# A change to a kernel

A Trainium2 kernel in raw Bass. Each change is traced through the code before it is run; then its result is given, and at the end why.

## The inputs

From the reference program:

~~~python
D_MODEL = 1024
BATCH = 1
SEQ = 256
DEPTH = 1
D_MIX = D_MODEL
CONV_WIDTH = D_MIX // 2
CONV_GROUPS = 8
CONV_K = 3
DN_WIDTH = D_MIX - CONV_WIDTH
DN_HEADS = 4
DN_HEAD_DIM = DN_WIDTH // DN_HEADS
DN_CONV_K = 4
DN_CHUNK = 64
IN_COLS = 3 * CONV_WIDTH + 4 * DN_WIDTH + 2 * DN_HEADS
MEM_LEN = 256
X_HEADS = 4
X_HEAD_DIM = D_MODEL // X_HEADS
PEER_HEADS = 8
PEER_KEYS = 128
PEER_EXPERTS = PEER_KEYS * PEER_KEYS
PEER_TOPK = 16
PEER_QDIM = 128
PEER_HALF = PEER_QDIM // 2
PEER_BLOCK = 128
EPS = 1e-6
DEPTH_2 = 2
GRID_W = 64
CTX_LEN = 256
N_MIXERS = 4
MIX_CONV = 0
MIX_POOL = 1
MIX_MLA = 2
MIX_CHUNK = 3
BRANCH = D_MODEL
CONV_WIDTH_2 = 31
POOL_WINDOWS = (2, 4, 8, 16)
POOL_GROUP = BRANCH // len(POOL_WINDOWS)
MLA_HEADS = D_MODEL // 128
MLA_NOPE = 128
MLA_ROPE = 64
MLA_V = 128
MLA_Q_RANK = 3 * D_MODEL // 8
MLA_KV_RANK = D_MODEL // 4
MLA_KVC = MLA_KV_RANK + MLA_ROPE
MLA_SCALE = (MLA_NOPE + MLA_ROPE) ** -0.5
ROPE_THETA = 10000.0
Q_BLOCK = 128
CHUNK = 128
def setup_inputs(seed=0):
    out = dict(first_inputs(seed))
    for name, value in second_inputs(seed + 1).items():
        if name != "x":
            out[name + "_2"] = value
    return out
def setup_inputs(seed=0):
    import zlib
    import numpy as np
    out = dict(_drawn_inputs(seed))
    spreads = {}
    factors = {'dn_norm': 5.277,
     'norm_x': 8.0,
     'norm_mem': 8.0,
     'norm_ffn': 15.006,
     'norm_final': 2.884,
     'norm_g_2': 3.661,
     'b_mod_2': 6.945,
     'cv_db_2': 8.0,
     'cv_ln_g_2': 7.356,
     'cv_ln_b_2': 33.805,
     'pl_scale_2': 6.447}
    for name, (base, spread) in spreads.items():
        noise = np.random.default_rng([zlib.crc32(name.encode()), seed]).standard_normal(out[name].shape)
        drawn = base * np.exp(spread * noise) if base else spread * noise
        out[name] = jnp.asarray(drawn.astype(out[name].dtype))
    for name, factor in factors.items():
        out[name] = (out[name] * factor).astype(out[name].dtype)
    return out
~~~

## The kernel

This version passes the check below. Parts that the changes do not touch are left out, as marked.

~~~python
from contextlib import ExitStack
import concourse.bass as bass
from concourse import mybir
F32 = mybir.dt.float32
U32 = mybir.dt.uint32
ALU = mybir.AluOpType
ACT = mybir.ActivationFunctionType
AX_X = mybir.AxisListType.X
P = 128
D = 1024
S = 256
KB = D // P
TT = S // P
# ... lines 14 to 18 left out
LOWEST = -3.0e38
COLS = {}
_n = 0
# ... lines 22 to 28 stand in the diff
CONST = {}
_n = 0
for _name, _w in (("ones", P), ("eps", 1), ("one", 1), ("iota16", 16), ("ident", P), ("upto", P), ("whole", P),
# ... lines 32 to 34 left out
NCONST = _n
NCONST_KEPT = CONST["count_inv"][0]
# ... lines 37 to 45 left out
LOADS = [(t, u) for t in range(TT) for u in CHAIN_UNITS[t]] + [(2, u) for u in LAST_UNITS]
# ... lines 47 to 52 left out
PAIRS = [(t, f"{u}{h}") for t in range(TT) for u in CHAIN_UNITS[t] for h in (("a", "b") if u.startswith("mem") else ("",))]
# ... lines 54 to 63 left out
for _i, _n in enumerate([f"{u}{g}" for u in ("c", "h", "z") for g in range(4)]
                        + [f"{u}{h}{g}" for u in ("mem_k0", "mem_k1", "mem_v0") for h in "ab" for g in range(4)]):
    FILLS[0].setdefault(FILL_FROM + _i // 2, []).append((_n[:-1], int(_n[-1])))
for _i, _n in enumerate([f"mem_v1{h}{g}" for h in "ab" for g in range(4)]):
    FILLS[0].setdefault(35 + _i // 2, []).append((_n[:-1], int(_n[-1])))
for _i, _n in enumerate([f"{u}{g}" for u in ("c", "h", "z") for g in range(4)]):
# ... lines 70 to 79 stand in the diff
               + ["intraT", "u", "wT"])
TILES = []
for _t in range(TT):
# ... lines 83 to 89 left out
G = 32
GROUPS = S // G
ROUNDS = 2 * GROUPS
# ... lines 93 to 97 left out
PER_TILE = SLOTS // TT
AUX = ["rep0.0", "rep0.1"]
for _q in range(GROUPS):
    AUX += ([f"back{_q - 1}"] if _q else []) + (["h3.0"] if _q == GROUPS // 2 else [])
    AUX += [f"rep{_q + 1}.{i}" for i in range(2)] if _q + 1 < GROUPS else []
AUX += [f"back{GROUPS - 1}", "h3.1"]
# ... lines 104 to 113 left out
for _s in range(64, 64 + 48):
    ROUTE_STEPS[_s] = [(10 + (_s - 64) // 8, 2 * ((_s - 64) % 8) + i) for i in range(2)]
CHAIN_STEPS = 53
# ... lines 117 to 123 stand in the diff
        sems = {}
        def sem(name):
            if name not in sems:
                sems[name] = ctx.enter_context(nc.semaphore(name))
            return sems[name]
        hA = sb("hA", [P, KB, S])
        xn = sb("xn", [P, KB, S])
        rinv = sb("rinv", [P, 1, S])
        wring = sb("wring", [P, W_SLOTS, KB, 512])
        cols = sb("cols", [P, NCOLS])
        const = sb("const", [P, NCONST_KEPT])
        small_w = sb("small_w", [P, KB, 8])
        modc = sb("modc", [P, 48])
        gmod = sb("gmod", [P, 2, KB])
# ... lines 138 to 144 stand in the diff
        hc_halo = sb("hc_halo", [P, 4, 2])
        dots = sb("dots", [P, 2, BATCH])
        gel = sb("gel", [P, 2, BATCH])
        arena = sb("arena", [P, 34308])
        ps = ctx.enter_context(nc.psum_tensor("ps", [P, 8, 512], F32))
        def col(name, i=0, n=1):
            return cols[:, COLS[name][0] + i:COLS[name][0] + i + n]
        def cst(name):
            return const[:, CONST[name][0]:CONST[name][0] + CONST[name][1]]
        ident, ones = cst("ident"), cst("ones")
        def area(first, n):
            return arena[:, first:first + n]
        def blocks(ap, b):
            return ap.rearrange("p (b t) -> p b t", b=b)
        def heads(first):
            return blocks(area(first, 512), NH)
        def flat(ap):
            return ap.rearrange("p a b -> p (a b)")
        def tokens(t):
            return slice(t * P, (t + 1) * P)
# ... lines 165 to 171 stand in the diff
        aq = blocks(area(R, 1024), KB)
# ... lines 173 to 178 stand in the diff
        qkv = blocks(area(M, 1536), 12)
        sq = blocks(area(M, 1024), KB)
        zT, oT = blocks(area(M, 512), 4), blocks(area(M + 1024, 512), 4)
        qkv_pad = area(M + 1536, 12 * 131).rearrange("p (b t) -> p b t", b=12)
        yT = blocks(area(M + 1536, 1024), KB)
        hc_pad = area(M + 2560, 4 * 130).rearrange("p (b t) -> p b t", b=4)
        M2 = M + 1536 + 12 * 131
        bT = blocks(area(M2, 512), 4)
        S_st = blocks(area(M2 + 512, 512), NH)
        norm2 = area(M2 + 1024, 1024)
        cT, o_norm = blocks(norm2[:, 0:512], 4), norm2[:, 512:1024]
        h3s = norm2[:, 0:512].rearrange("p (t i n) -> p t i n", t=2, i=2)
        M3 = M2 + 2048
        mem_kT = blocks(area(M3, 2048), KB)
        mem_v = area(M3 + 2048, 2048).rearrange("p (m n) -> p m n", m=2)
# ... lines 194 to 200 stand in the diff
        diag = area(M5 + 1888, 128).rearrange("p (s j b) -> p s j b", s=2, j=BATCH)
        hot = spare[:, 0:512].rearrange("p (s j a) -> p s j a", s=2, j=TOPK)
        cand, scr = spare[:, 0:256], spare[:, 256:512]
# ... lines 204 to 211 left out
        hB = blocks(area(12288, 2048), KB)
        ypad = area(0, 8 * 286).rearrange("p (b t) -> p b t", b=KB)
        sgb = blocks(area(2304, 512), 2)
        odd_taps = area(2816, S)
        products = [area(3072 + S * i, S) for i in range(PRODUCTS)]
        yc, gT, ycn = (blocks(area(5120 + 2048 * i, 2048), KB) for i in range(3))
        vpad = area(14336, 8 * 272).rearrange("p (b t) -> p b t", b=KB)
        win = [area(16512 + 544 * i, 544).rearrange("p (b t) -> p b t", b=2) for i in range(4)]
        pooled = blocks(area(18944, 2048), KB)
        count_inv = area(20992, 1024)
        sq_all = blocks(area(M3, 2048), KB)
        rms, root1, both = (area(M3 + 2048 + S * i, S).unsqueeze(1) for i in range(3))
        counts = {}
        def post(ins, name):
            counts[name] = counts.get(name, 0) + 1
            ins.then_inc(sem(name), 1)
            return counts[name]
        def signal(eng, name, n=1):
            counts[name] = counts.get(name, 0) + n
            eng.sem_inc(sem(name), n)
        def did(eng, ins, name):
            n = post(ins, name)
            eng.wait_ge(sem(name), n)
            return n
        def need(eng, name, n=1):
            eng.wait_ge(sem(name), n)
        def tile_bank(name):
            return 4 + TILE_NO[name] % TILE_BANKS
        def tile_ps(name):
            return ps[:, tile_bank(name), :]
        def tile_heads(name):
            return blocks(tile_ps(name), NH)
# ... lines 244 to 250 left out
        def pair_ps(t, name):
            return ps[:, PAIR_NO[t, name] % PAIR_BANKS, :]
# ... lines 253 to 258 left out
        def last_ps(p):
            return ps[:, p % LAST_BANKS, :]
# ... lines 261 to 265 left out
        aux_ps = ps[:, 2, :]
# ... lines 267 to 270 left out
            eng.wait_ge(sem("aux_free"), AUX_NO[name] + 1)
        def acc_ps(q):
            return ps[:, 7 if q % 2 else 3, 0:256]
# ... lines 274 to 283 stand in the diff
                if (t, u) == (2, "cv_ab2"):
                    sp.wait_ge(sem("chain_done"), TT)
                    sp.dma_start(count_inv, const_d[:, NCONST_KEPT:]).then_inc(sem("count_in"), 16)
                    sp.wait_ge(sem("row_free6"), GATHERS // RING)
                    sp.wait_ge(sem("row_free7"), GATHERS // RING)
                elif before and before[-1][0] == 2:
                    sp.wait_ge(sem("last_pairs"), FIRST_LAST[before[-1][1]] + LAST_PAIRS[before[-1][1]])
                elif before:
                    b, v = before[-1]
                    sp.wait_ge(sem("pairs"), PAIR_NO[b, v + "b" if v.startswith("mem") else v] + 1)
                if u == "grp":
                    sp.dma_start(wring[:, slot, 0:4, :].rearrange("p k n -> p (k n)"), grp_d).then_inc(sem(f"w_in{slot}"), 16)
                else:
# ... lines 297 to 323 stand in the diff
                    pool.wait_ge(sem("routed"), n // TOPK + 1)
                if n >= RING:
                    pool.wait_ge(sem(f"row_free{b}"), n // RING)
                pool.indirect_dma_start(ring[b], None, uv_d, bass.IndirectOffsetOnAxis(ap=idx[:, n:n + 1], axis=0)
                                        ).then_inc(sem(f"row_in{b}"), 16)
            for i, b in enumerate(CONV_POOL):
                for tap in range(1, CV_TAPS):
# ... lines 331 to 334 left out
                    post(pool.tensor_tensor(yc[:, b], products[(n - 1) % PRODUCTS] if tap == 1 else yc[:, b], products[n % PRODUCTS], ALU.add), "conv_sum")
# ... lines 336 to 338 left out
        def _(pe):
# ... lines 340 to 374 left out
            def quarter(t, name, g):
# ... lines 376 to 379 left out
                if name.startswith("mem_k"):
                    if name == "mem_k0a" and g == 0:
                        need(pe, "mem_n", KB)
                    for k in range(4 * (g % 2), 4 * (g % 2) + 4):
                        j = g // 2
                        mm = pe.matmul(out[:, j * S:(j + 1) * S], lhsT=w[:, k, (2 * half + j) * P:(2 * half + j + 1) * P],
                                       rhs=mem_n[:, k, :], start=(k == 0), stop=(k == KB - 1))
                elif memory:
                    for k in range(2 * g, 2 * g + 2):
                        mm = pe.matmul(out, lhsT=mem_n[:, k, half * P:(half + 1) * P], rhs=w[:, k, :],
                                       start=(k == 0), stop=(k == KB - 1))
                else:
                    for k in range(KB):
                        mm = pe.matmul(out[:, g * P:(g + 1) * P], lhsT=w[:, k, g * P:(g + 1) * P], rhs=xn[:, k, tokens(t)],
# ... lines 394 to 405 stand in the diff
                    o = out[:, h * P:(h + 1) * P]
                    if transpose:
                        mm = pe.transpose(o, lhs(h), ident)
# ... lines 409 to 412 left out
                if AUX_NO[name]:
                    pe.wait_ge(sem("aux_free"), AUX_NO[name])
            def repeated_tokens(q, i):
# ... lines 416 to 422 stand in the diff
                pe.wait_ge(sem("y_tok"), q + 1)
                aux_begin(f"back{q}")
                for i in range(2):
                    mm = pe.transpose(aux_ps[:, i * P:(i + 1) * P], ysb[q % 2][:, i * P:(i + 1) * P], ident)
                post(mm, "aux")
            def h3_sums(t):
                pe.wait_ge(sem("h3_squares"), t + 1)
                aux_begin(f"h3.{t}")
                for i in range(2):
                    for k in range(KB):
                        weight = gain2[:, k:k + 1].broadcast_to([P, P]) if i else ones
                        mm = pe.matmul(aux_ps[:, i * P:(i + 1) * P], lhsT=weight, rhs=sq[:, k, :], start=(k == 0), stop=(k == KB - 1))
                post(mm, "aux")
            def slot(s):
# ... lines 437 to 439 left out
                for j in range(BATCH):
# ... lines 441 to 443 left out
                    for c in range(4):
                        mm = pe.matmul(acc_ps(q)[G * c:G * (c + 1), :], lhsT=diag[:, s % 2, j, :], rhs=ring[b][:, D + 256 * c:D + 256 * (c + 1)],
                                       start=(p == 0 and j == 0), stop=(p == PER_GROUP - 1 and j == BATCH - 1))
                    mm.then_inc(sem(f"row_free{b}"), 1)
                if p == 2 and q:
                    tokens_back(q - 1)
# ... lines 450 to 457 stand in the diff
                def seg(i, h):
                    return qkv[:, 4 * i + h, :]
                def halves(name, first):
# ... lines 461 to 467 left out
                unit(t, "q", x, step, ready=lambda k: need(pe, "xn", 7 * t + 2) if k == 0 else None,
# ... lines 469 to 487 left out
                pe.matmul(out[:, 0:4], lhsT=cst("upto"), rhs=tiny[:, 8], start=True, stop=True)
                post(pe.matmul(out[:, 4:8], lhsT=cst("whole"), rhs=tiny[:, 8], start=True, stop=True), "tiles")
                four(f"gB.{t}", lambda h: tiny[:, 8, h:h + 1].broadcast_to([P, P]), lambda h: cst("upto"))
# ... lines 491 to 590 left out
                unit(t, "xq0", x, step, ready=halves("xn", 7 * t + 3), between=lambda: sum_channels(f"ss_h1.{t}", sq, P, half_squares))
# ... lines 592 to 629 left out
                unit(t, "pq0", x, step, ready=halves("xn", 7 * t + 5), between=lambda: sum_channels(f"ss_h2.{t}", sq, P, half_squares2))
                def key_scores(r):
                    need(pe, "pq", 2 * t + r + 1)
                    pe.wait_ge(sem("keys_in"), 16 * (t + 1))
                    for half in range(2):
                        rows = slice(64 * half, 64 * half + 64)
                        out = tile_begin(f"scores{r}{half}.{t}")
                        for q in range(4):
                            for h in range(4):
                                mm = pe.matmul(out[G * h:G * (h + 1), q * KEYS:(q + 1) * KEYS], lhsT=pq[rows, 4 * r + h, G * q:G * (q + 1)],
                                               rhs=keys[rows, 4 * r + h, :], start=True, stop=True)
# ... lines 641 to 646 stand in the diff
            at = [0]
# ... lines 648 to 665 stand in the diff
                for u, g in FILLS[1].get(at[0], ()):
                    quarter(1, u, g)
                at[0] += 1
            chain(1, beside)
            for s in range(CHAIN_STEPS, SLOTS):
                slot(s)
            tokens_back(GROUPS - 1)
# ... lines 673 to 693 left out
            for i in range(4):
                last_unit(f"cv_ab{i}", xn, ready=(lambda k: need(pe, "shifted", k + 1)) if i == 0 else None)
            last_unit("cv_g0", xn)
# ... lines 697 to 705 left out
            last_unit("cv_g1", xn, between=lambda: mean_of(range(KB - 1)))
# ... lines 707 to 711 left out
            last_unit("pl_v0", xn, ready=lambda k: need(pe, "shifted", KB + k + 1))
            for n in ("pl_v1", "pl_g0", "pl_g1"):
                last_unit(n, xn)
# ... lines 715 to 729 left out
        def _(act):
            def go(ins, name):
                return did(act, ins, name)
# ... lines 733 to 745 left out
            def gate_exp(r):
                act.wait_ge(sem("gate_arg"), r + 1)
                act.activation(gexp, gexp, ACT.Exp, accum_out=gsum).then_inc(sem("gate_exp"), 1)
            def repeated_tokens(q, i):
                aux_ready(act, f"rep{q}.{i}")
                if q >= 2:
                    need(act, "dots", (q - 1) * 2 * TOPK)
                aux_used_wait(act, act.copy(x_rep[q % 2][:, 512 * i:512 * (i + 1)], aux_ps), f"rep{q}.{i}")
                signal(act, "x_rep")
# ... lines 755 to 759 left out
            def h3_squares(t):
                need(act, "h2y", 4 * (t + 1))
                go(act.activation(sq, hA[:, :, tokens(t)], ACT.Square), "h3_squares")
            def h3_copy(t):
                aux_ready(act, f"h3.{t}")
                aux_used_wait(act, act.copy(h3s[:, t].rearrange("p i n -> p (i n)"), aux_ps[:, 0:256]), f"h3.{t}")
                signal(act, "h3_sums")
            def slot(s):
# ... lines 768 to 770 left out
                if p in (11, 13) and q + 1 < GROUPS:
                    repeated_tokens(q + 1, p // 2 - 5)
                if p == 5 and q == GROUPS // 2:
                    h3_squares(0)
                if p == 8 and q == GROUPS // 2:
# ... lines 776 to 784 left out
            def filled(t, u):
                pair_ready(act, t, u)
                if u == "c":
                    pair_used_wait(act, act.copy(cT, blocks(pair_ps(t, u), 4)), t, u)
                    signal(act, "cT")
                elif u == "z":
                    table(False)
                    pair_used_wait(act, act.activation(zT, blocks(pair_ps(t, u), 4), ACT.Silu), t, u)
                    signal(act, "zT")
                elif u.startswith("mem_k"):
                    b = 4 * int(u[5]) + 2 * "ab".index(u[6])
                    pair_used_wait(act, act.copy(mem_kT[:, b:b + 2, :], blocks(pair_ps(t, u), 2)), t, u)
# ... lines 797 to 801 left out
            def chain(t, step):
                h = hA[:, :, tokens(t)]
# ... lines 804 to 807 left out
                    tile_ready(act, f"{name}.{t}")
                    tile_used_wait(act, act.copy(dst, tile_heads(f"{name}.{t}")), f"{name}.{t}")
                    signal(act, done)
# ... lines 811 to 828 stand in the diff
                step()
                def qkv_in(i):
                    u = "qkv"[i]
# ... lines 832 to 834 left out
                    pair_used_wait(act, act.copy(qkv_pad[:, 4 * i:4 * i + 4, 3:3 + P], blocks(pair_ps(t, u), 4)), t, u)
                    signal(act, "qkv_in")
                def qkv_silu(i):
# ... lines 838 to 840 left out
                    go(act.activation(v, v, ACT.Silu), "qkv_act")
                step()
                qkv_in(0)
                if t == 0:
                    tile_ready(act, "ss_mem.0")
                    inverse_root(tile_ps("ss_mem.0")[:, 0:S], norm2[:, 0:S], 1.0 / D, "rinv_mem", "ss_mem.0")
# ... lines 847 to 854 left out
                for i in range(2):
                    if t == 0 and i == 0:
                        need(act, "mem_n", KB)
                    go(act.activation(blocks(norm2[:, 512 * i:512 * (i + 1)], 4), qkv[:, 4 * i:4 * i + 4, :], ACT.Square), "qk_squares")
# ... lines 859 to 865 left out
                go(act.activation(tiny[:, 2], tiny[:, 1], ACT.Exp, scale=-1.0), "act_step")
                go(act.activation(tiny[:, 5], tiny[:, 4], ACT.Exp, scale=-1.0), "act_step")
                if t == 0:
                    go(act.activation(tiny[:, 6], col("a_log", 0, NH), ACT.Exp), "act_step")
                go(act.activation(tiny[:, 5], tiny[:, 5], ACT.Ln, bias=cst("one")), "ln_z")
                pair_ready(act, t, "b")
                pair_used_wait(act, act.copy(bT, blocks(pair_ps(t, "b"), 4)), t, "b")
# ... lines 873 to 880 left out
                go(act.activation(E, E, ACT.Exp, scale=-1.0), "E")
# ... lines 882 to 911 left out
                act.dma_start(keys, keys_d).then_inc(sem("keys_in"), 16)
# ... lines 913 to 925 left out
                inverse_root(tile_ps(f"ss_h1.{t}")[:, 0:P], rinv[:, 0, tokens(t)], 1.0 / D, "rinv", f"ss_h1.{t}")
                step()
                step()
                for g in range(2):
                    step()
                    need(act, "att_max", 2 * t + g + 1)
                    for i in range(2):
                        h_no = 2 * g + i
                        ins = act.activation(prob[:, h_no], tile_ps(f"att_s{g}.{t}")[:, i * S:(i + 1) * S], ACT.Exp,
                                             bias=tiny[:, 14, h_no:h_no + 1], scale=float(S) ** -0.5, accum_out=tiny[:, 15, h_no:h_no + 1])
# ... lines 936 to 961 left out
                inverse_root(tile_ps(f"ss_h2.{t}")[:, 0:P], rinv[:, 0, tokens(t)], 1.0 / D, "rinv", f"ss_h2.{t}")
# ... lines 963 to 969 left out
                    signal(act, "scores")
                step()
                score_copy(0, 0)
# ... lines 973 to 978 stand in the diff
                step()
                score_copy(1, 0)
                step()
                score_copy(1, 1)
            act.dma_start(const[:, 0:CONST_FIRST], const_d[:, 0:CONST_FIRST]).then_inc(sem("const_in"), 16)
            at = [0]
            def fill():
                for u in FILLED[0].get(at[0], ()):
                    if u != "h":
# ... lines 988 to 995 stand in the diff
                for u in FILLED[1].get(at[0], ()):
                    if u != "h":
                        filled(1, u)
                at[0] += 1
            chain(1, beside)
            for s in range(CHAIN_STEPS, SLOTS):
                slot(s)
            tokens_out(GROUPS - 1)
# ... lines 1004 to 1006 left out
            inverse_root(h3s[:, :, 0], rms[:, 0].rearrange("p (t n) -> p t n", t=TT), 1.0 / D, "last_root")
            need(act, "h3_mean", 1)
            inverse_root(both[:, 0], both[:, 0], 1.0 / D, "last_root")
            def shifted(layer):
                for k in range(KB):
                    need(act, "unshifted", KB * layer + k + 1)
                    last = post(act.activation(xn[:, k], xn[:, k], ACT.Identity, bias=modc[:, 24 * layer + k:24 * layer + k + 1]), "shifted")
                need(act, "shifted", last)
            shifted(0)
            def tap_products(i, first, last):
                b = CONV_POOL[i]
                for tap in range(first, last):
# ... lines 1019 to 1022 left out
                    w = col("cv_dw", 8 * tap + b)
                    x = ypad[:, b, tap:tap + S]
                    if tap == 0:
                        post(act.activation(products[n % PRODUCTS], x, ACT.Identity, scale=w, bias=col("cv_db", b)), "product")
                    else:
                        post(act.activation(products[n % PRODUCTS], x, ACT.Copy, scale=w), "product")
# ... lines 1029 to 1033 left out
            def gate_silu(u, i):
                p = FIRST_LAST[u] + i
                last_ready(act, p)
                last_used_wait(act, act.activation(gT[:, 2 * i:2 * i + 2, :], blocks(last_ps(p), 2), ACT.Silu), p)
                signal(act, "gT")
            def sums_root(name, out, done):
                tile_ready(act, name)
                inverse_root(tile_ps(name)[:, 0:S], out, 1.0 / D, done, name)
            table(False)
            go(act.activation(warm[:], cst("one"), ACT.Sigmoid), "warm")
# ... lines 1044 to 1060 left out
            tile_used_wait(act, act.activation(rms[:, 0], tile_ps("mean")[:, 0:S], ACT.Copy, scale=1.0 / D), "mean")
# ... lines 1062 to 1080 left out
            for i in range(4):
                p = FIRST_LAST["pl_v0"] + i
                last_ready(act, p)
                last_used_wait(act, act.copy(vpad[:, 2 * i:2 * i + 2, 8:8 + S], blocks(last_ps(p), 2)), p)
# ... lines 1085 to 1089 left out
        def _(dve):
            V = nc.vector
            def go(ins, name="dve_step"):
                return did(dve, ins, name)
            B4 = [P, 2, TOPK, TOPK]
            def route(step, r):
# ... lines 1096 to 1119 left out
                elif step == 5:
                    so_far()
                    done(V.tensor_copy(topf, topi))
                    done(V.tensor_tensor(cand.rearrange("p (a b) -> p a b", a=TOPK), topv[:, 0].unsqueeze(2).broadcast_to(B4[:1] + B4[2:]),
                                         topv[:, 1].unsqueeze(1).broadcast_to(B4[:1] + B4[2:]), ALU.add))
# ... lines 1125 to 1134 left out
                elif step == 9:
                    so_far()
                    done(V.max_index(posn[:, 8:16], best[:, 8:16], scr))
                    post(V.tensor_tensor(gexp, best, best[:, 0:1].broadcast_to([P, TOPK]), ALU.subtract), "gate_arg")
# ... lines 1139 to 1145 left out
                elif step == 12:
                    so_far()
                    done(V.tensor_tensor(hot, pabf.unsqueeze(3).broadcast_to(B4),
                                         cst("iota16").unsqueeze(1).unsqueeze(1).broadcast_to(B4), ALU.is_equal))
                elif step == 13:
                    so_far()
                    done(V.tensor_tensor(hot, hot, topf.unsqueeze(2).broadcast_to(B4), ALU.mult))
                    dve.wait_ge(sem("gate_exp"), r + 1)
                    done(V.reciprocal(gsum, gsum))
                elif step == 14:
                    so_far()
                    done(V.tensor_reduce(picked, hot, AX_X, ALU.add))
                    done(V.tensor_tensor(gate[:, r * TOPK:(r + 1) * TOPK], gexp, gsum.broadcast_to([P, TOPK]), ALU.mult))
                elif step == 15:
                    so_far()
                    post(V.scalar_tensor_tensor(out=idx[:, r * TOPK:(r + 1) * TOPK], in0=picked[:, 0],
                                                scalar=float(KEYS), in1=picked[:, 1], op0=ALU.mult, op1=ALU.add), "routed")
            def group_done(q):
                aux_ready(dve, f"back{q}")
                h = hA[:, :, G * q:G * (q + 1)].rearrange("p (j i) t -> p i j t", i=2)
                y = aux_ps[:, 0:256].rearrange("p (i j t) -> p i j t", i=2, j=4)
                go(V.tensor_tensor(h[:, 0], y[:, 0], h[:, 0], ALU.add))
# ... lines 1168 to 1175 stand in the diff
                go(V.tensor_tensor(gain2[:], col("norm_final", 0, KB), col("norm_final", 0, KB), ALU.mult), "gain2")
                go(V.tensor_tensor(gain_both[:], col("norm_final", 0, KB), gmod[:, 0], ALU.mult))
            def slot(s):
                q, p = divmod(s, PER_GROUP)
                if p == 0:
                    need(dve, "x_rep", 2 * (q + 1))
                for j in range(BATCH):
                    n = BATCH * s + j
                    b = n % RING
                    dve.wait_ge(sem(f"row_in{b}"), 16 * (n // RING + 1))
                    post(V.tensor_tensor_reduce(out=ring[b][:, 0:D], in0=ring[b][:, 0:D], in1=x_rep[q % 2], scale=1.0, scalar=0.0,
# ... lines 1187 to 1193 stand in the diff
                dve.wait_ge(sem("gelu"), s + 1)
                if p % 8 == 0:
                    dve.wait_ge(sem("route"), counts["route"])
# ... lines 1197 to 1199 left out
                for j in range(BATCH):
                    n = BATCH * s + j
                    post(V.tensor_scalar(diag[:, s % 2, j], cst("stack"), gel[:, s % 2, j:j + 1], gate[:, n:n + 1],
                                         ALU.mult, ALU.mult), "diag")
            def chain(t, step):
                h, x = hA[:, :, tokens(t)], xn[:, :, tokens(t)]
                r = rinv[:, :, tokens(t)]
                def gained(gain, half=None):
                    k = slice(0, KB) if half is None else slice(4 * half, 4 * half + 4)
                    n = k.stop - k.start
                    go(V.tensor_tensor(x[:, k], h[:, k], col(gain, k.start, n).unsqueeze(2).broadcast_to([P, n, P]), ALU.mult), "xn")
                def rooted(u, dst, done):
                    pair_ready(dve, t, u)
                    pair_used_wait(dve, V.tensor_tensor(dst, blocks(pair_ps(t, u), 4), r.broadcast_to([P, 4, P]), ALU.mult), t, u)
                    signal(dve, done)
                def residual(u, half, gain):
                    k = slice(4 * half, 4 * half + 4)
                    pair_ready(dve, t, u)
                    pair_used_wait(dve, V.tensor_tensor(h[:, k], blocks(pair_ps(t, u), 4), h[:, k], ALU.add), t, u)
                    signal(dve, "resid")
                    gained(gain, half)
                if t == 0:
                    go(V.memset(qkv_pad[:, :, 0:3], 0.0), "pads")
                    dve.wait_ge(sem("cols_in"), 16)
                else:
                    go(V.tensor_copy(qkv_pad[:, :, 0:3], qkv_halo[:]), "pads")
                dve.wait_ge(sem(f"x_in{t}"), 16)
# ... lines 1227 to 1229 left out
                go(V.tensor_tensor(x, x, r.broadcast_to([P, KB, P]), ALU.mult), "xn")
                def qkv_conv(i):
                    need(dve, "qkv_in", 3 * t + i + 1)
                    for b in range(4 * i, 4 * i + 4, 4):
                        for tap in range(DN_TAPS):
                            for k in range(b, b + 4):
                                w = col("dn_conv_w", 12 * tap + k)
# ... lines 1237 to 1239 left out
                                else:
                                    need(dve, "dn_tap", last - 3)
                                    last = post(V.scalar_tensor_tensor(out=qkv[:, k], in0=src, scalar=w, in1=qkv[:, k],
                                                                       op0=ALU.mult, op1=ALU.add), "dn_tap")
# ... lines 1244 to 1249 left out
                if t == 0:
                    dve.wait_ge(sem("mem_in"), 16)
# ... lines 1252 to 1263 left out
                tile_used_wait(dve, V.tensor_tensor(tiny[:, 3], lg[:, 4:8], col("dt_bias", 0, NH), ALU.add), f"logits.{t}")
# ... lines 1265 to 1322 left out
                tile_used_wait(dve, V.tensor_tensor(T_T, tile_heads(f"NT.{t}"), mask("ident"), ALU.add), f"NT.{t}")
# ... lines 1324 to 1373 left out
                for c in (2 * t, 2 * t + 1):
# ... lines 1375 to 1387 left out
                    if c < 3:
                        tile_ready(dve, f"dS{c}")
                        if c:
                            tile_used_wait(dve, V.tensor_tensor(S_st, S_aged, tile_heads(f"dS{c}"), ALU.add), f"dS{c}")
# ... lines 1392 to 1399 left out
                go(V.tensor_tensor(zT, zT, blocks(o_norm, 4), ALU.mult))
                go(V.scalar_tensor_tensor(out=yT[:, 4:8], in0=oT, scalar=col("dn_norm"), in1=zT, op0=ALU.mult, op1=ALU.mult), "y_dn")
# ... lines 1402 to 1411 left out
                def att_scaled(g):
# ... lines 1413 to 1415 left out
                    go(V.tensor_tensor(p2, p2, tiny[:, 15, 2 * g:2 * g + 2].unsqueeze(2).broadcast_to([P, 2, S]), ALU.mult), "prob")
# ... lines 1417 to 1431 left out
                    step()
                    residual(f"xo{half}", half, "norm_ffn")
                step()
# ... lines 1435 to 1440 stand in the diff
                    for i in range(TOPK):
                        route(i, 0)
                step()
                step()
                rooted("pq1", pq[:, 4:8], "pq")
                go(V.tensor_tensor(x, x, r.broadcast_to([P, KB, P]), ALU.mult), "xn")
                step()
                step()
                need(dve, "scores", 4 * t + 4)
# ... lines 1450 to 1455 stand in the diff
            def gated_conv(t):
                if t:
                    V.tensor_copy(hc_pad[:, :, 0:2], hc_halo[:]).then_inc(sem("hc_edge"), 1)
# ... lines 1459 to 1463 left out
                pair_used_wait(dve, V.tensor_tensor(hc_pad[:, :, 2:2 + P], blocks(pair_ps(t, "h"), 4), cT, ALU.mult), t, "h")
            chain(0, fill)
            at[0] = 0
            def beside():
                slot(at[0])
                if "h" in FILLED[1].get(at[0], ()):
                    gated_conv(1)
                at[0] += 1
            chain(1, beside)
            for s in range(CHAIN_STEPS, SLOTS):
                slot(s)
            group_done(GROUPS - 1)
            def norm_mod(src, gain, by):
                for k in range(KB):
                    last = post(V.scalar_tensor_tensor(out=xn[:, k], in0=src[:, k], scalar=gain[:, k:k + 1], in1=by,
                                                       op0=ALU.mult, op1=ALU.mult), "unshifted")
                need(dve, "unshifted", last)
            def by_tile(ap):
                return ap.rearrange("p (t n) -> p t n", t=TT)
# ... lines 1483 to 1488 left out
            norm_mod(hA, gain_both, both[:, 0])
            for k in range(KB):
                last = post(V.scalar_tensor_tensor(out=hB[:, k], in0=hA[:, k], scalar=col("norm_final", k), in1=root1[:, 0],
# ... lines 1492 to 1498 left out
            def conv_taps(b, first=0, end=CV_TAPS):
                last = counts.get("tap", 0)
                for tap in range(first, end):
                    w = col("cv_dw", 8 * tap + b)
                    x = ypad[:, b, tap:tap + S]
                    acc = odd_taps if tap % 2 else yc[:, b]
                    if tap == 0:
                        last = post(V.tensor_scalar(acc, x, w, col("cv_db", b), ALU.mult, ALU.add), "tap")
                    elif tap == 1:
                        last = post(V.tensor_scalar(acc, x, w, None, ALU.mult), "tap")
                    else:
                        need(dve, "tap", last - 1)
                        last = post(V.scalar_tensor_tensor(out=acc, in0=x, scalar=w, in1=acc, op0=ALU.mult, op1=ALU.add), "tap")
# ... lines 1512 to 1545 left out
            def gated_residual(unit0, src, dst, layer, name):
                for i in range(4):
                    p = FIRST_LAST[unit0] + i
                    last_ready(dve, p)
                    for j in range(2):
                        k = 2 * i + j
                        ins = V.scalar_tensor_tensor(out=dst[:, k], in0=last_ps(p)[:, j * S:(j + 1) * S],
# ... lines 1553 to 1563 left out
            norm_mod(hA, gmod[:, 1], rms[:, 0])
            dve.wait_ge(sem("count_in"), 16)
            for g in range(4):
# ... lines 1567 to 1569 left out
                for i in range(g + 1):
                    step = 1 << i
                    n -= step
                    go(V.tensor_tensor(win[i][:, :, 0:n], src[:, :, 0:n], src[:, :, step:step + n], ALU.add))
                    src = win[i]
                first = 8 - w // 2
                inv = count_inv[:, g * S:(g + 1) * S].unsqueeze(1).broadcast_to([P, 2, S])
# ... lines 1577 to 1579 left out
            for g in range(4):
# ... lines 1581 to 1583 left out
                for j in range(2):
                    k = 2 * g + j
                    ins = V.scalar_tensor_tensor(out=ycn[:, k], in0=last_ps(p)[:, j * S:(j + 1) * S], scalar=col("pl_scale", k),
# ... lines 1587 to 1592 left out
            gated_residual("pl_out0", hA, hB, 1, "result")
def kernel(**inputs):
    import numpy as np
    import concourse.bacc as bacc
    from concourse.bass_utils import run_bass_kernel_spmd
    a = {n: np.asarray(v) for n, v in inputs.items()}
    f4 = np.float32
    def colmajor(v):
        return np.ascontiguousarray(v.reshape(-1, P).T)
    def to_blocks(x):
        return np.ascontiguousarray(x.T.reshape(-1, P, x.shape[0]).transpose(1, 0, 2))
    def unit(w, c=None):
        return w.reshape(KB, P, 512).transpose(1, 0, 2).reshape(P, KB * 512)
# ... lines 1606 to 1612 left out
        g[f"cv_g{i}"], g[f"cv_out{i}"], g[f"pl_out{i}"] = cv[:, 2048 + 512 * i:2560 + 512 * i], a["cv_w_out_2"][0][:, s], a["pl_w_out_2"][0][:, s]
        g[f"pl_v{i}"], g[f"pl_g{i}"] = pv[:, s], pv[:, 1024 + 512 * i:1536 + 512 * i]
    for i in range(4):
# ... lines 1616 to 1627 stand in the diff
    same = i // CHUNK == j // CHUNK
    const = np.zeros((P, NCONST), f4)
    def put(name, v):
        const[:, CONST[name][0]:CONST[name][0] + CONST[name][1]] = v
# ... lines 1632 to 1639 left out
    t = np.arange(S)
    put("count_inv", np.concatenate([1.0 / (np.clip(t + w - w // 2, 0, S) - np.clip(t - w // 2, 0, S)) for w in (2, 4, 8, 16)]))
    put("iota16", np.arange(16))
    put("stack", np.arange(P)[:, None] % G == np.arange(G)[None, :])
    put("eps", EPS)
# ... lines 1645 to 1651 stand in the diff
        "uv": np.concatenate([a["expert_u"][0], a["expert_v"][0]], axis=1),
    }
    nc = bacc.Bacc("TRN2", target_bir_lowering=False, num_devices=1)
    args = [nc.dram_tensor(f"{n}_dram", v.shape, mybir.dt.from_np(v.dtype), kind="ExternalInput").ap() for n, v in arrays.items()]
    out = nc.dram_tensor("out", (P, KB, S), F32, kind="ExternalOutput").ap()
    build(nc, *args, out)
    r = run_bass_kernel_spmd(nc, [{f"{n}_dram": v for n, v in arrays.items()}], core_ids=[0])
    o = r.results[0]["out"]
    return np.ascontiguousarray(o.transpose(2, 1, 0).reshape(1, S, D))
~~~

## The check

Each version is built for the chip and then run in the instruction-level simulator with its race detector on. The run must end, and the outputs must be finite and agree with the reference within bounds. A version can fail by a data race, a semaphore race, a deadlock, NaN or inf, wrong values, a read of memory that it has not written, or a refusal by the build. The simulator fills memory that was never written with NaN and refuses most reads of bytes that still belong to an earlier tile.

## Change 1, to the kernel above

~~~diff
--- before.py
+++ after.py
@@ -22,7 +22,7 @@
 for _name, _w in (("norm_mix", 8), ("norm_x", 8), ("norm_mem", 8), ("norm_ffn", 8), ("norm_final", 8),
                   ("norm_g0", 8), ("norm_g1", 8), ("conv_w", TAPS * 4), ("dn_conv_w", DN_TAPS * 12),
                   ("dn_norm", 1), ("cv_dw", CV_TAPS * 8), ("cv_db", 8), ("ln_g", 8), ("ln_b", 8),
-                  ("pl_scale", 8), ("b_mod", 48), ("c", 8), ("a_log", 4), ("dt_bias", 4)):
+                  ("pl_scale", 8), ("b_mod", 48), ("a_log", 4), ("dt_bias", 4)):
     COLS[_name] = (_n, _w)
     _n += _w
 NCOLS = _n
@@ -70,10 +70,9 @@
     FILLS[1].setdefault(FILL_FROM + _i, []).append((_n[:-1], int(_n[-1])))
 FILLED = [{s + 1: [u for u, g in f if g == 3] for s, f in FILLS[t].items()} for t in range(TT)]
 MOD_CHUNKS = 24
-MOD_SUMS = 4
-MOD_STEP = {}
-for _i in range(MOD_CHUNKS):
-    MOD_STEP.setdefault(8 + (15 * _i) // 8, []).append(_i)
+MOD_BUFFERS = 4
+MOD_STEP = {**{s: 1 for s in range(12, 26)}, **{s: 2 for s in range(27, 35)}, **{s: 1 for s in range(35, 41)},
+            **{s: 2 for s in range(41, 47)}}
 TILE_BANKS = 3
 CHAIN_TILES = (["logits", "ss_q", "ss_k", "gcum", "gB", "ktok", "vtok", "KK", "QK", "NT"]
                + ["P2", "PT2", "T2", "TT2", "P4", "PT4", "T4", "TT4", "P8", "T8", "TT8", "Y32", "T32", "TT32", "Y64", "TT64"]
@@ -117,7 +116,7 @@
 PRODUCTS = 8
 CONV_POOL = (1, 5)
 CONV_DVE = (0, 2, 3, 4, 6, 7)
-def build(nc, x_t, mem_t, cols_d, const_d, small_d, keys_d, units_d, grp_d, mod_d, uv_d, out_d, dbg=None):
+def build(nc, x_t, mem_t, cols_d, c_d, const_d, small_d, keys_d, units_d, grp_d, mod_d, uv_d, out_d, dbg=None):
     with ExitStack() as ctx:
         def sb(name, shape, dt=F32):
             return ctx.enter_context(nc.sbuf_tensor(name, shape, dt))
@@ -138,7 +137,6 @@
         gain2 = sb("gain2", [P, KB])
         gain_both = sb("gain_both", [P, KB])
         warm = sb("warm", [P, 1])
-        silu_c = sb("silu_c", [P, KB])
         gl = sb("gl", [P, 4, NH])
         tiny = sb("tiny", [P, 16, NH])
         qkv_halo = sb("qkv_halo", [P, 12, 3])
@@ -165,7 +163,7 @@
         ring = [area(2048 * b, 2048) for b in range(6)] + [wring[:, 2, 4 * i:4 * i + 4, :].rearrange("p k n -> p (k n)") for i in range(2)]
         mem_n = blocks(area(0, 2048), KB)
         mem_sq = blocks(area(2048, 2048), KB)
-        mod_w = area(4096, 4096).rearrange("p (s k n) -> p s k n", s=2, k=KB)
+        mod_w = area(4096, 8192).rearrange("p (s b d) -> p s b d", s=MOD_BUFFERS, b=2)
         R = 12288
         kbe, kdec, vbeta, qdec, E, N_, NT, T_, T_T, off32, off64, intra, Y = (heads(R + 512 * i) for i in range(13))
         intraT, u_tok, wT, v_new, S_aged, egB = E, N_, NT, T_, off32, Y
@@ -173,6 +171,7 @@
         prob = area(R + 1024, 1024).rearrange("p (h m) -> p h m", h=NH)
         probT = area(R + 2048, 1024).rearrange("p (h m t) -> p h m t", h=NH, m=2)
         ao = blocks(area(R + 3072, 1024), KB)
+        first_x = blocks(area(R + 1024, 256), KB)
         pq = blocks(area(R + 4096, 1024), KB)
         keys = blocks(area(R + 5120, 1024), PH)
         M = R + 13 * 512
@@ -194,7 +193,7 @@
         M4 = M3 + 4096
         all_scores = area(M4, 2048)
         x_rep = [area(M4 + 2048 + 1024 * i, 1024) for i in range(2)]
-        mod_p = x_rep[1].rearrange("p (s n) -> p s n", s=MOD_SUMS)
+        silu_c = x_rep[1]
         M5 = M4 + 4096
         spare = area(M5, 1376)
         ysb = [area(M5 + 1376 + 256 * i, 256) for i in range(2)]
@@ -274,10 +273,8 @@
         block = ctx.enter_context(nc.Block())
         @block.sync
         def _(sp):
-            for t in range(TT):
-                sp.dma_start(hA[:, :, tokens(t)], x_t[:, :, tokens(t)]).then_inc(sem(f"x_in{t}"), 16)
-                if t == 0:
-                    sp.dma_start(cols[:], cols_d).then_inc(sem("cols_in"), 16)
+            sp.dma_start(hA[:, :, tokens(0)], x_t[:, :, tokens(0)]).then_inc(sem("x_in0"), 16)
+            sp.dma_start(cols[:], cols_d).then_inc(sem("cols_in"), 16)
             for n, (t, u) in enumerate(LOADS):
                 slot = LOAD_SLOT[n]
                 before = [LOADS[i] for i in range(n) if LOAD_SLOT[i] == slot]
@@ -297,27 +294,21 @@
                     a = UNITS.index(u)
                     sp.dma_start(wring[:, slot].rearrange("p k n -> p (k n)"),
                                  units_d[a if a < UNITS.index("grp") else a - 1]).then_inc(sem(f"w_in{slot}"), 16)
+                if n == 0:
+                    sp.dma_start(mem_n, mem_t).then_inc(sem("mem_in"), 16)
+                if n == 2:
+                    sp.dma_start(hA[:, :, tokens(1)], x_t[:, :, tokens(1)]).then_inc(sem("x_in1"), 16)
             for i in range(4):
                 need(sp, "result", 2 * (i + 1))
                 sp.dma_start(out_d[:, 2 * i:2 * i + 2], hB[:, 2 * i:2 * i + 2]).then_inc(sem("stored"), 16)
             sp.wait_ge(sem("stored"), 4 * 16)
         @block.gpsimd
         def _(pool):
-            pool.wait_ge(sem("w_in0"), 16)
-            for i in range(2):
-                pool.dma_start(mod_w[:, i].rearrange("p k n -> p (k n)"), mod_d[i]).then_inc(sem(f"mod_in{i}"), 16)
-            need(pool, "silu_c")
+            pool.wait_ge(sem("w_in1"), 16)
             for i in range(MOD_CHUNKS):
-                w = mod_w[:, i % 2]
-                pool.wait_ge(sem(f"mod_in{i % 2}"), 16 * (i // 2 + 1))
-                did(pool, pool.tensor_tensor(w, w, silu_c[:].unsqueeze(2).broadcast_to([P, KB, 256]), ALU.mult), "pool_step")
-                did(pool, pool.tensor_tensor(w[:, 0:4], w[:, 0:4], w[:, 4:8], ALU.add), "pool_step")
-                did(pool, pool.tensor_tensor(w[:, 0:2], w[:, 0:2], w[:, 2:4], ALU.add), "pool_step")
-                if i >= MOD_SUMS:
-                    need(pool, "mod_sum", i - MOD_SUMS + 1)
-                did(pool, pool.tensor_tensor(mod_p[:, i % MOD_SUMS], w[:, 0], w[:, 1], ALU.add), "mod_part")
-                if i + 2 < MOD_CHUNKS:
-                    pool.dma_start(w.rearrange("p k n -> p (k n)"), mod_d[i + 2]).then_inc(sem(f"mod_in{i % 2}"), 16)
+                if i >= MOD_BUFFERS:
+                    pool.wait_ge(sem("mod_dot"), 2 * (i - MOD_BUFFERS + 1))
+                pool.dma_start(mod_w[:, i % MOD_BUFFERS].rearrange("p b d -> p (b d)"), mod_d[i]).then_inc(sem(f"mod_in{i % MOD_BUFFERS}"), 16)
             for n in range(GATHERS):
                 b = n % RING
                 if n % TOPK == 0:
@@ -394,12 +385,6 @@
                                        start=(k == 0), stop=(k == KB - 1))
                 if g == 3:
                     post(mm, "pairs")
-            def mod_chunk(i):
-                need(pe, "mod_part", i + 1)
-                for j in range(2):
-                    mm = pe.matmul(ps[:, 7, 2 * i + j:2 * i + j + 1], lhsT=mod_p[:, i % MOD_SUMS, j * P:(j + 1) * P], rhs=cst("one"),
-                                   start=True, stop=True)
-                post(mm, "mod_sum")
             def four(name, lhs, rhs, transpose=False):
                 out = tile_begin(name)
                 for h in range(NH):
@@ -416,7 +401,8 @@
                 aux_begin(f"rep{q}.{i}")
                 for j in range(4):
                     for c in range(4):
-                        mm = pe.matmul(aux_ps[G * c:G * (c + 1), j * P:(j + 1) * P], lhsT=xn[:, 4 * i + j, G * q:G * (q + 1)],
+                        mm = pe.matmul(aux_ps[G * c:G * (c + 1), j * P:(j + 1) * P],
+                                       lhsT=xn[:, 4 * i + j, G * q:G * (q + 1)] if q else first_x[:, 4 * i + j, :],
                                        rhs=ident, start=True, stop=True)
                 post(mm, "aux")
             def tokens_back(q):
@@ -450,8 +436,8 @@
                 if p == 7 and q == GROUPS // 2:
                     h3_sums(0)
                 if p in (10, 12) and q + 1 < GROUPS:
-                    if p == 10 and q + 1 == GROUPS // 2:
-                        need(pe, "xn", 14)
+                    if p == 10 and (q == 0 or q + 1 == GROUPS // 2):
+                        need(pe, "xn", 14 if q else 7)
                     repeated_tokens(q + 1, p // 2 - 5)
             def chain(t, step):
                 x = xn[:, :, tokens(t)]
@@ -641,6 +627,10 @@
                         post(mm, "tiles")
                         step()
                 key_scores(0)
+                if t == 0:
+                    need(pe, "first_x", 1)
+                    for i in range(2):
+                        repeated_tokens(0, i)
                 unit(t, "pq1", x, step)
                 key_scores(1)
             pe.wait_ge(sem("const_in"), 16)
@@ -648,18 +638,9 @@
             def fill():
                 for u, g in FILLS[0].get(at[0], ()):
                     quarter(0, u, g)
-                for i in MOD_STEP.get(at[0], ()):
-                    mod_chunk(i)
                 at[0] += 1
             chain(0, fill)
             assert at[0] == CHAIN_STEPS
-            for s, chunks in MOD_STEP.items():
-                if s >= CHAIN_STEPS:
-                    for i in chunks:
-                        mod_chunk(i)
-            need(pe, "xn", 7)
-            for i in range(2):
-                repeated_tokens(0, i)
             at[0] = 0
             def beside():
                 slot(at[0])
@@ -811,18 +792,18 @@
                 act.wait_ge(sem(f"x_in{t}"), 16)
                 go(act.activation(sq, h, ACT.Square), "squares")
                 if t == 0:
-                    act.dma_start(mem_n, mem_t).then_inc(sem("mem_in"), 16)
                     act.dma_start(small_w[:], small_d).then_inc(sem("small_in"), 16)
                     act.dma_start(const[:, CONST_FIRST:], const_d[:, CONST_FIRST:NCONST_KEPT]).then_inc(sem("const2_in"), 16)
+                    act.dma_start(silu_c, c_d).then_inc(sem("c_in"), 16)
                     act.wait_ge(sem("const_in"), 16)
                     table(True)
                 step()
                 tile_ready(act, f"ss_x.{t}")
                 inverse_root(tile_ps(f"ss_x.{t}")[:, 0:P], rinv[:, 0, tokens(t)], 1.0 / D, "rinv", f"ss_x.{t}")
                 if t == 0:
-                    act.wait_ge(sem("cols_in"), 16)
+                    act.wait_ge(sem("c_in"), 16)
                     table(False)
-                    go(act.activation(silu_c[:], col("c", 0, KB), ACT.Silu), "silu_c")
+                    go(act.activation(silu_c, silu_c, ACT.Silu), "silu_c")
                     act.wait_ge(sem("mem_in"), 16)
                     go(act.activation(mem_sq, mem_n, ACT.Square), "mem_squares")
                     table(True)
@@ -973,6 +954,8 @@
                 step()
                 score_copy(0, 1)
                 if t == 0:
+                    for i in range(2):
+                        repeated_tokens(0, i)
                     gate_exp(0)
                 step()
                 step()
@@ -988,8 +971,6 @@
                         filled(0, u)
                 at[0] += 1
             chain(0, fill)
-            for i in range(2):
-                repeated_tokens(0, i)
             at[0] = 0
             def beside():
                 slot(at[0])
@@ -1168,8 +1149,8 @@
                 aux_used_wait(dve, V.tensor_tensor(h[:, 1], y[:, 1], h[:, 1], ALU.add), f"back{q}")
                 signal(dve, "h2y")
             def modulation():
-                dve.wait_ge(sem("mod_sum"), MOD_CHUNKS)
-                go(V.tensor_tensor(modc[:], ps[:, 7, 0:48], col("b_mod", 0, 48), ALU.add), "mod_read")
+                dve.wait_ge(sem("mod_dot"), 2 * MOD_CHUNKS)
+                go(V.tensor_tensor(modc[:], modc[:], col("b_mod", 0, 48), ALU.add), "mod_read")
                 for layer in range(2):
                     go(V.scalar_tensor_tensor(out=gmod[:, layer], in0=modc[:, 24 * layer + 8:24 * layer + 16], scalar=1.0,
                                               in1=col(f"norm_g{layer}", 0, KB), op0=ALU.add, op1=ALU.mult))
@@ -1187,7 +1168,7 @@
                                                 op0=ALU.mult, op1=ALU.add, accum_out=dots[:, s % 2, j:j + 1]), "dots")
                 for r, i in ROUTE_STEPS[s]:
                     route(i, r)
-                if s == 4:
+                if s == 0:
                     modulation()
                 if p == 3 and q:
                     group_done(q - 1)
@@ -1435,6 +1416,8 @@
                 step()
                 need(dve, "rinv", 3 * t + 3)
                 rooted("pq0", pq[:, 0:4], "pq")
+                if t == 0:
+                    go(V.tensor_tensor(first_x, x[:, :, 0:G], r[:, :, 0:G].broadcast_to([P, KB, G]), ALU.mult), "first_x")
                 step()
                 step()
                 if t == 0:
@@ -1450,6 +1433,14 @@
                 signal(dve, "chain_done")
             at = [0]
             def fill():
+                for m in range(counts.get("mod_dot", 0), counts.get("mod_dot", 0) + MOD_STEP.get(at[0], 0)):
+                    i = m // 2
+                    if m == 0:
+                        need(dve, "silu_c", 1)
+                    dve.wait_ge(sem(f"mod_in{i % MOD_BUFFERS}"), 16 * (i // MOD_BUFFERS + 1))
+                    w = mod_w[:, i % MOD_BUFFERS, m % 2]
+                    post(V.tensor_tensor_reduce(out=w, in0=w, in1=silu_c, scale=1.0, scalar=0.0,
+                                                op0=ALU.mult, op1=ALU.add, accum_out=modc[:, m:m + 1]), "mod_dot")
                 if "h" in FILLED[0].get(at[0], ()):
                     gated_conv(0)
                 at[0] += 1
@@ -1616,12 +1607,12 @@
         g[f"cv_ab{i}"] = np.concatenate([cv[:, c:c + P] for k in (2 * i, 2 * i + 1) for c in (P * k, 1024 + P * k)], axis=1)
     units = np.stack([unit(g[u]) for u in UNITS if u != "grp"])
     grp = np.ascontiguousarray(a["pl_w_grp_2"][0].reshape(4, 2, P, 256).transpose(2, 0, 1, 3).reshape(P, 2048))
-    mod = np.ascontiguousarray(a["w_mod_2"].reshape(2, KB, P, 12, 256).transpose(0, 3, 2, 1, 4).reshape(MOD_CHUNKS, P, KB * 256))
+    mod = np.ascontiguousarray(a["w_mod_2"].reshape(2, D, 12, 2, P).transpose(0, 2, 4, 3, 1).reshape(MOD_CHUNKS, P, 2 * D))
     parts = {"norm_mix": a["norm_mix"], "norm_x": a["norm_x"], "norm_mem": a["norm_mem"], "norm_ffn": a["norm_ffn"],
              "norm_final": a["norm_final"], "norm_g0": a["norm_g_2"][0], "norm_g1": a["norm_g_2"][1],
              "conv_w": a["conv_w"], "dn_conv_w": a["dn_conv_w"], "dn_norm": a["dn_norm"], "cv_dw": a["cv_dw_2"],
              "cv_db": a["cv_db_2"], "ln_g": a["cv_ln_g_2"], "ln_b": a["cv_ln_b_2"], "pl_scale": a["pl_scale_2"],
-             "b_mod": a["b_mod_2"], "c": a["c_2"]}
+             "b_mod": a["b_mod_2"]}
     cols = np.concatenate([colmajor(parts[n]) if n in parts else
                            np.broadcast_to(a["dn_a_log" if n == "a_log" else "dn_dt_bias"][0], (P, NH)) for n in COLS], axis=1)
     i, j = np.indices((P, P))
@@ -1645,7 +1636,7 @@
     put("one", 1)
     arrays = {
         "x_t": to_blocks(a["x"][0]), "mem_t": to_blocks(a["mem"][0]),
-        "cols": np.ascontiguousarray(cols), "const": const,
+        "cols": np.ascontiguousarray(cols), "c": np.ascontiguousarray(np.broadcast_to(a["c_2"].reshape(1, D), (P, D))), "const": const,
         "small": np.ascontiguousarray(w_in[:, 3584:3592].reshape(KB, P, 8).transpose(1, 0, 2)),
         "keys": np.ascontiguousarray(a["peer_keys"][0].transpose(1, 3, 0, 2).reshape(P, PH, KEYS)),
         "units": units, "grp": grp, "mod": mod,
~~~

### Trace

1. The diff, in order:
   - COLS loses "c".
   - MOD_SUMS gives way to MOD_BUFFERS = 4. MOD_STEP becomes a map from step to a number of dot products.
   - `build` takes `c_d`.
   - `silu_c` moves from its own tensor to `x_rep[1]`.
   - `mod_w` grows to arena 4096..12288 as four buffers. `first_x` is new at R+1024, 256 wide.
   - SP issues mem_n after load 0 and the second half of hA after load 2.
   - Pool only streams the mod chunks (mod_in0..3, mod_dot).
   - PE loses `mod_chunk`. Its rep0 moves into chain 0 and reads `first_x`. A wait for xn 7 moves to slot 10.
   - ACT loads c, drops its cols_in wait, and does its rep0 after `score_copy(0, 1)`.
   - DVE computes the dots into modc, runs `modulation` at s == 0, and writes `first_x`.
   - The host relayouts mod and adds the array c.

2. COLS without "c". The offsets of a_log and dt_bias come from the same loop that the host's `for n in COLS` follows, and `parts` drops "c" as well. The arrays run x_t, mem_t, cols, c, const, and the signature runs `cols_d, c_d, const_d`, so they agree. c is [128,1024], and so is `silu_c`.

3. ACT's lost `cols_in` wait. ACT later reads `col("a_log", 0, NH)`. Is the DMA still ordered before it? DVE does `dve.wait_ge(sem("cols_in"), 16)` before any of its chain 0 arithmetic. ACT runs `need(act, "mem_n", KB)` before the a_log Exp, and mem_n is produced by DVE after that wait. The order survives through DVE.

4. Dot count. Steps 12..25 give 14, steps 27..34 give 16, steps 35..40 give 6, and steps 41..46 give 12: 48 in all, which is 2 * MOD_CHUNKS. The last step is 46, below CHAIN_STEPS = 53. `range(counts.get(...))` is fixed before `post` raises the count, so each trip starts at the right m.

5. Layout. `reshape(2, D, 12, 2, P).transpose(0, 2, 4, 3, 1)` gives [2,12,P,2,D]. Chunk i = 12*layer + c, and half b holds output column (2c+b)*128+p. With m = 2i+b, m = 24*layer + 2c + b, the column that `modc[:, 24 * layer + k]` reads. The input index d is natural both in mod and in c. `modc` and b_mod are both 48 wide.

6. Streaming. First trip: i = 0..3 is sent after w_in1 reaches 16, and the load into slot 1 waits on nothing from Pool. Chunk 4 waits for mod_dot 2, after dots 0 and 1 have read and overwritten buffer 0. Those dots waited for mod_in0 at 16, so only one DMA is in flight per semaphore. Middle trip: i = 12 waits for mod_dot 18 (chunk 8), and DVE waits for mod_in0 at 64. Last: i = 23 waits for 40 (chunk 19), and DVE waits for mod_in3 at 96, six DMAs. Each wait needs all 16 increments, as the Trainium skill's DMA page requires. No cycle: Pool needs earlier dots, and each dot needs an earlier chunk.

7. `silu_c` before the first dot. ACT issues the DMA of c, waits for c_in 16, runs Silu in place and posts silu_c. DVE does `need(dve, "silu_c", 1)` at m = 0. All 1024 columns are written. The region was already mod_p during chain 0, with the same extent, so no new neighbour is touched.

8. When is `x_rep[1]` overwritten? ACT writes it for q = 1 after aux rep1.0, which PE issues in slot 10 after `need(pe, "xn", 14 if q else 7)`. The seventh xn post is DVE's last multiply of chain 0, after step 46, so every dot has read `silu_c` by then. Ordered.

9. `mod_w` now covers ring[4] and ring[5] too. Could a gather land in a buffer still being read? Pool's first gather waits for `routed` 1. DVE posts that in `route(15, 0)`, at its step 49 (53 less the four steps that follow), while the last dot is at 46. The DMAs were consumed through mod_in waits before those dots. The printed chain 0 users below 12288 are mem_n (0..2048) and mem_sq (2048..4096), so 8192..12288 is free. The names in left-out lines 204 to 211 cannot be checked.

10. mem_n and hA. mem_n is now loaded from SP, with nothing writing 0..2048 before it. Its readers in ACT and DVE still wait for mem_in 16. hA's second half is read in chain 1 after x_in1 by both ACT and DVE. SP reaches load 2 without needing chain 1.

11. `first_x` lies on prob (R+1024). Is prob dead? DVE writes it after `rooted("pq0", ...)`, hence after the xo products and the residuals, which follow the PE reads of prob through probT and ao. pq starts at R+4096 and keys at R+5120. Then PE does `need(pe, "first_x", 1)`. The shapes are [P,8,32] for x, r broadcast from [P,1,32], and 256 floats out. The value equals that of the later in-place x*r. vbeta in chain 1 shares the area, and its input vtok comes from PE matmuls after the rep reads. The skill's TensorE page says matmuls start and complete in program order.

12. aux handshake. PE issues rep0.0 with no wait, then rep0.1 waits for aux_free 1. ACT frees it after the copy, once `score_copy(0, 1)` is done, whose tile PE posted before rep0. Could ACT stall earlier? Both stand at step 49: PE has pq1's two steps and two key steps left, and ACT has four `step()` calls left. ACT's fills need PE quarters of the step before. DVE's route waits for gate_exp, which follows ACT's rep copies. Those need only first_x, posted by DVE at step 47. No cycle.

13. Bank 2 was not used by aux in chain 0 before. Pair tiles go to `PAIR_NO % PAIR_BANKS` under one count for both chains, and chain 1 already ran beside aux on bank 2, so the modulus cannot reach bank 2. Tiles use 4..6, and bank 7 now serves odd groups only.

14. The moved PE wait. rep1..rep3 read xn of tile 0, and the first is at slot 10 of q = 0, where xn 7 is now awaited. q = 3 awaits 14 for rep4. `first_x` posts under its own name, so the xn counts of 7 per tile hold.

15. `modulation` at s == 0 waits for mod_dot 48, already issued on DVE, then adds b_mod in place. The skill says a same-engine read after write needs a semaphore, and that wait is one. The operands are SBUF fp32, so they are legal for VectorE. SBUF shrinks slightly.

16. Weighing: the riskiest new access is `first_x` on top of prob, read by PE at step 49. `need(pe, "first_x", 1)` and the residual's pair wait close it. Second is `silu_c` in `x_rep[1]`, closed by the xn 7 wait. The residue is unseen aliasing in lines left out. The forecast is a pass.

Verdict before the run: it passes the check (chance of passing: 87 in 100).

### Result

The version passed the check. It also gave the right result on a Trainium2 chip.

## Why change 1 passed

A near version failed with a data race:

~~~text
RaceCondition: Single-core race (core 0)
WRITE(arena) without proper synchronization with prior op WRITE(arena) that updates mod_in3 to 96, but this WRITE only waited on mod_in3 >= 80. Both are SDMA packets (numbered per (queue, engine) ring, over the whole run, in the order their producers registered them): prior is packets on SWDGE queue 0 (qPoolDynamic) engines 0,1,2,3,4,5,6,7,8,9,10,11,12,13,14,15 (#23 on engine 0); current is packets on SWDGE queue 0 (qPoolDynamic) engines 0,1,2,3,4,5,6,7,8,9,10,11,12,13,14,15 (#29 on engine 0): same ring (engine 0), but no packet from #23 up to (not including) #29 carries DMB or WB, and a bit o [cut]
[cut]
~~~

From that version to this one:

~~~diff
--- before.py
+++ after.py
@@ -72,6 +72,6 @@
 MOD_CHUNKS = 24
 MOD_BUFFERS = 4
-MOD_STEP = {**{s: 1 for s in range(12, 26)}, **{s: 2 for s in range(27, 35)}, **{s: 1 for s in range(37, 41)},
-            **{s: 2 for s in range(41, 47)}, 49: 2}
+MOD_STEP = {**{s: 1 for s in range(12, 26)}, **{s: 2 for s in range(27, 35)}, **{s: 1 for s in range(35, 41)},
+            **{s: 2 for s in range(41, 47)}}
 TILE_BANKS = 3
 CHAIN_TILES = (["logits", "ss_q", "ss_k", "gcum", "gB", "ktok", "vtok", "KK", "QK", "NT"]
~~~

The risk lies where the mod stream and the gathers share bytes. `mod_w` is now `area(4096, 8192)`, so buffer 3 spans 10240 to 12288, which is also `ring[5]`. Pool issues chunk 23 there after waiting for mod_dot 40, which implies only mod_in3 at 80. Gather 5 then needs only `routed` at 1, because `row_free` waits start at n = RING.

What orders them is DVE's program. In this version `MOD_STEP` ends with two dots at step 46. Both wait for mod_in3 at 96, and they stand before the `route(i, 0)` loop, which four `step()` calls (49 to 52) follow. So `routed` at 1 implies that chunk 23 has landed.

The near version put dots 46 and 47 at `49: 2`, after `routed` was posted. Nothing before gather 5 then waited for 96, as the message says: the later write "only waited on mod_in3 >= 80". Its packets #23 and #29 fit chunk 23 and gather 5, a likely reading.

The rule is in the message and on the Trainium skill's DMA page: one queue does not order two DMAs that write the same bytes; the full completion count does. In the kernel before the change, `mod_w` covered `ring[2]` and `ring[3]`, and Pool itself waited for every `mod_in` before any gather. How the near version behaves on a chip was not run.

The trace in hindsight. The forecast was right. Step 9 decided it: `routed` 1 comes after the last dot at 46, and the chunks are consumed through mod_in waits before that. Step 6 supplied the exact values, 40 for the last Pool wait and 96 for mod_in3. Step 16 ranked `first_x` and `silu_c` as the riskiest accesses, while the near failure was at the `ring[5]` overlap that step 9 had closed. Step 9's unseen aliasing, step 13's bank modulus and step 12's count of PE steps in `pq1` rested partly on left-out lines. The pass settles that the simulator met no conflict or deadlock there, and the chip run gave the right result.

To carry over. When a streamed buffer is enlarged over a later DMA ring and its consumer moves to another engine, check that the last chunk's full completion wait comes before the signal that releases the first write into each shared slot. Moving a consumer a few steps past that signal removes the order even on one DMA queue.
